# A change to a kernel

A Trainium2 kernel in raw Bass. Each change is traced through the code before it is run; then its result is given, and at the end why.

## The inputs

From the reference program:

~~~python
D_MODEL = 1024
BATCH = 1
SEQ = 1024
DEPTH = 1
DA_HEADS = 4
DA_HALF = 64
DA_VDIM = 2 * DA_HALF
DA_WIDTH = DA_HEADS * DA_VDIM
ROPE_THETA = 500000.0
ROPE_DIM = DA_HALF // 4
QBLK = 128
RET_HEADS = 4
RET_KDIM = 128
RET_VDIM = 128
RET_WIDTH = RET_HEADS * RET_VDIM
RET_THETA = 10000.0
RCHUNK = 128
SPLIT_SIZES = [DA_WIDTH, DA_WIDTH, DA_WIDTH,
               RET_HEADS * RET_KDIM, RET_HEADS * RET_KDIM, RET_WIDTH, RET_WIDTH,
               D_MODEL, D_MODEL]
IN_COLS = sum(SPLIT_SIZES)
N_GROUPS = 4
EXPERTS_PER_GROUP = 8
N_EXPERTS = N_GROUPS * EXPERTS_PER_GROUP
TOP_K = 2
EXPERT_FF = 512
MOE_BLOCK = 128
EPS = 1e-6
kernel_name = "hybrid_diffattn_retention_hiermoe"
_drawn_inputs = setup_inputs
def setup_inputs(seed: int = 0) -> dict:
    key = jax.random.key(seed)
    ks = jax.random.split(key, 24)
    nrm = lambda k, shape, fan: jax.random.normal(k, shape, jnp.float32) * fan ** -0.5
    gain = lambda k, shape: 1.0 + 0.02 * jax.random.normal(k, shape, jnp.float32)
    L = DEPTH
    x = jax.random.normal(ks[0], (BATCH, SEQ, D_MODEL), jnp.float32)
    offsets = jax.random.randint(ks[1], (BATCH, 1), 0, 1024, jnp.int32)
    positions = (offsets + jnp.arange(SEQ, dtype=jnp.int32)[None, :]).astype(jnp.int32)
    return {
        "x": x,
        "positions": positions,
        "norm1_g": gain(ks[2], (L, D_MODEL)),
        "w_in": nrm(ks[3], (L, D_MODEL, IN_COLS), D_MODEL),
        "q_norm_g": gain(ks[4], (L, DA_HALF)),
        "k_norm_g": gain(ks[5], (L, DA_HALF)),
        "lambda_q1": 0.1 * jax.random.normal(ks[6], (L, DA_HALF), jnp.float32),
        "lambda_k1": 0.1 * jax.random.normal(ks[7], (L, DA_HALF), jnp.float32),
        "lambda_q2": 0.1 * jax.random.normal(ks[8], (L, DA_HALF), jnp.float32),
        "lambda_k2": 0.1 * jax.random.normal(ks[9], (L, DA_HALF), jnp.float32),
        "diff_subln_g": gain(ks[10], (L, DA_VDIM)),
        "ret_gn_g": gain(ks[11], (L, RET_WIDTH)),
        "ret_gn_b": 0.02 * jax.random.normal(ks[12], (L, RET_WIDTH), jnp.float32),
        "w_branch_a": nrm(ks[13], (L, DA_WIDTH, D_MODEL), DA_WIDTH),
        "w_branch_b": nrm(ks[14], (L, RET_WIDTH, D_MODEL), RET_WIDTH),
        "w_out": nrm(ks[15], (L, D_MODEL, D_MODEL), D_MODEL),
        "norm2_g": gain(ks[16], (L, D_MODEL)),
        "w_group_router": nrm(ks[17], (L, D_MODEL, N_GROUPS), D_MODEL),
        "b_group_router": 0.01 * jax.random.normal(ks[18], (L, N_GROUPS), jnp.float32),
        "w_expert_router": nrm(ks[19], (L, D_MODEL, N_EXPERTS), D_MODEL),
        "b_expert_router": 0.01 * jax.random.normal(ks[20], (L, N_EXPERTS), jnp.float32),
        "w_gate": nrm(ks[21], (L, N_EXPERTS, D_MODEL, EXPERT_FF), D_MODEL),
        "w_up": nrm(ks[22], (L, N_EXPERTS, D_MODEL, EXPERT_FF), D_MODEL),
        "w_down": nrm(ks[23], (L, N_EXPERTS, EXPERT_FF, D_MODEL), EXPERT_FF),
    }
def setup_inputs(seed=0):
    import zlib
    import numpy as np
    out = dict(_drawn_inputs(seed))
    spreads = {}
    factors = {'q_norm_g': 3.25,
     'k_norm_g': 2.864,
     'lambda_q1': 2.716,
     'lambda_k2': 7.36,
     'diff_subln_g': 9.941,
     'ret_gn_g': 15.885,
     'ret_gn_b': 15.703,
     'b_group_router': 12.827,
     'b_expert_router': 14.238,
     'norm2_g': 4.525}
    for name, (base, spread) in spreads.items():
        noise = np.random.default_rng([zlib.crc32(name.encode()), seed]).standard_normal(out[name].shape)
        drawn = base * np.exp(spread * noise) if base else spread * noise
        out[name] = __import__('jax').numpy.asarray(drawn.astype(out[name].dtype))
    for name, factor in factors.items():
        out[name] = (out[name] * factor).astype(out[name].dtype)
    return out
~~~

## The kernel

This version passes the check below. Parts that the changes do not touch are left out, as marked.

~~~python
from contextlib import ExitStack
import math
import numpy as np
import concourse.bass as bass
from concourse import mybir
ALU = mybir.AluOpType
ACT = mybir.ActivationFunctionType
AX_X = mybir.AxisListType.X
F32 = mybir.dt.float32
F32R = mybir.dt.float32r
I32 = mybir.dt.int32
BF16 = mybir.dt.bfloat16
DS = bass.ds
P = 128
# ... lines 15 to 20 left out
N_EXP = 32
# ... lines 22 to 26 left out
DMA = 16
# ... lines 28 to 31 left out
def expert_at(j):
    return j % N_GROUPS * 8 + j // N_GROUPS
def use_of(e, c):
    if c < 4:
        return max(6 * e - 2, 0) + c
    return min(6 * e + 8, 6 * N_EXP - 2) + c - 4
PIECES = sorted((use_of(e, c), e, c) for e in range(N_EXP) for c in range(6))
assert [q for q, _, _ in PIECES] == list(range(6 * N_EXP))
# ... lines 40 to 82 left out
def decoder_layer(nc, T):
    with ExitStack() as ctx:
# ... lines 85 to 91 left out
        def sb(name, shape, dt=F32, at=None):
            size = int(np.prod(shape[1:])) * mybir.dt.size(dt)
            return nc.alloc_sbuf_tensor_at(name, shape, dt, offset=place(size) if at is None else at)
# ... lines 95 to 98 left out
        KIB = 1024
# ... lines 100 to 119 left out
        R_HT, R_A, R_B, R_OT = place(64 * KIB), place(24 * KIB), place(32 * KIB), place(32 * KIB)
# ... lines 121 to 123 left out
        wA_in = sb("wA_in", [P, N_KD, 384], F32, at=R_A)
        wAL = sb("wAL", [P, N_KD, 384], F32R, at=R_A)
        wAH = sb("wAH", [P, N_KD, 384], F32R, at=R_A + 12 * KIB)
# ... lines 127 to 180 left out
        wC_at = [R_A, R_B]
# ... lines 182 to 196 left out
        x2T = sb("x2T", [P, 2, 4, 128], F32, at=R_A)
        x2_sq = sb("x2_sq", [P, 512], F32, at=R_A + 4 * KIB)
# ... lines 199 to 208 left out
                return nc.alloc_sbuf_tensor_at(name, shape, dt, offset=here)
            return take
        rt = region(oTH_at, oTH_end - 12 * KIB)
        consts_late.append(rt("consts_late", [P, N_CONST - LATE]))
        ssq = rt("ssq", [P, 2, 8])
        ms2 = rt("ms2", [P, 2, 8])
        rstd2 = rt("rstd2", [P, 8])
        gmax = rt("gmax", [P, 8])
        gsc = rt("gsc", [P, 4])
        gtop = rt("gtop", [P, 1])
        gneg = rt("gneg", [P, 4])
        el = rt("el", [P, 4, 8])
        vtop = rt("vtop", [P, 8, 8])
        itop = rt("itop", [P, 8], mybir.dt.uint32)
        eidx = rt("eidx", [P, 8, 2])
        posm = rt("posm", [P, 2, 32])
        pos = rt("pos", [P, 8, 2])
        wsel = rt("wsel", [P, 8, 2])
        gtf = rt("gtf", [P, 8, 2])
        cur_ids = rt("cur_ids", [P, 1], I32)
        cur_ids2 = rt("cur_ids2", [P, 1], I32)
        cur_w = rt("cur_w", [P, 1])
        cur_r = rt("cur_r", [P, 1])
        late_at = oTH_end - 12 * KIB
        before = sb("before", [P, 9, 32], F32R, at=late_at)
        count_masks = sb("count_masks", [P, 256], F32R, at=late_at + 2 * KIB)
        keyid1 = sb("keyid1", [P, 8, 2, 32], F32R, at=late_at + 4 * KIB)
        sorted3 = sb("sorted3", [P, 3, 16, 32], F32, at=late_at + 6 * KIB)
        oh = sorted3[:, 0, :, :].rearrange("p (t c) e -> p t c e", c=2)
# ... lines 238 to 244 stand in the diff
        rs = region(R_WORK + 16 * KIB, R_WORK + 20 * KIB)
        ids_rows = rs("ids_rows", [P, 256], I32)
        ids2_rows = rs("ids2_rows", [P, 256], I32)
        w_rows = rs("w_rows", [P, 256])
        r_rows = rs("r_rows", [P, 256])
        rc = region(merged_at[1] + 16 * KIB, merged_at[1] + 16 * KIB + 1152)
        counts_f = rc("counts_f", [P, 33])
        counts_i = rc("counts_i", [P, 33], I32)
        gdiff = rc("gdiff", [P, 8, 4])
        gexp = rc("gexp", [P, 8, 4])
        gsum = rc("gsum", [P, 8])
        pgrp = rc("pgrp", [P, 8])
        vdiff = rc("vdiff", [P, 8])
        vexp = rc("vexp", [P, 8])
        vden = rc("vden", [P, 8])
        ro = region(merged_at[1], merged_at[1] + 16 * KIB)
        pos_i = ro("pos_i", [P, 16], I32)
        slot_i = ro("slot_i", [P, 16], I32)
        blk_i = ro("blk_i", [P, 16], I32)
        slotf = ro("slotf", [P, 16])
        blkf = ro("blkf", [P, 16])
        key = ro("key", [P, 16])
        pick2 = [ro(f"pick2_{i}", [P, 128], F32R) for i in range(2)]
        keyid = [ro(f"keyid{i}", [P, 2, 256], F32R) for i in range(2)]
        key_w = [ro(f"key_w{i}", [P, 2, 256]) for i in range(2)]
        slot_at = [R_HT, R_HT + 16 * KIB, R_WORK, R_B, R_B + 16 * KIB, R_OT, R_OT + 16 * KIB, merged_at[1],
                   R_HT + 32 * KIB, R_HT + 48 * KIB]
        w_in6 = [sb(f"w_slot{i}", [P, 2048], F32, at=slot_at[i]) for i in range(N_SLOTS)]
# ... lines 273 to 279 stand in the diff
        hid = sb("hid", [P, 512], F32, at=R_A + 14 * KIB)
        hidH = sb("hidH", [P, 4, 128], F32R, at=R_A + 16 * KIB)
        hidL = sb("hidL", [P, 4, 128], F32R, at=R_A + 18 * KIB)
        PROJ = [psum("proj0", [P, 512]), psum("proj1", [P, 512])]
        SC = psum("scores", [P, 2, 1024])
        TB = psum("turned", [P, 512])
        OB = psum("outs", [P, 512])
        x2_dram = nc.dram_tensor("x2_rows", (1024, 1024), F32, kind="Internal").ap()
        out_rows = T["out"][0]
        w_in_v = T["w_in"][0].rearrange("(k p) c -> p k c", p=P)
        wa_v = T["w_branch_a"][0].rearrange("(k p) c -> p k c", p=P)
        wb_v = T["w_branch_b"][0].rearrange("(k p) c -> p k c", p=P)
        wo_v = T["w_out"][0].rearrange("(k p) c -> p k c", p=P)
        x_v = T["x"][0].rearrange("(i p) d -> p i d", p=P)
        out_v = T["out"][0].rearrange("(i p) d -> p i d", p=P)
        x2_v = x2_dram.rearrange("(i p) d -> p i d", p=P)
        wg_v = T["w_gate"][0].rearrange("e (p k) f -> e p (k f)", p=P)
        wu_v = T["w_up"][0].rearrange("e (p k) f -> e p (k f)", p=P)
        wd_v = T["w_down"][0].rearrange("e (p k) n -> e p (k n)", p=P)
        def bank(n):
            if n < 4:
                return SC[:, n // 2, (n % 2) * 512:(n % 2) * 512 + 512]
            return [PROJ[0], PROJ[1], TB, OB][n - 4][:, :]
        def x_bank(i, half):
            return bank(2 * half + (1 if i else 0))
        names = """pos_in late_in g1_in consts_in gains_in small_in x_in0 x_in1 x_in2 x_in3 x_sq_done x_ms_done x_rstd_done
            xn_done xT_done hH_done hL_done lam_step ang_step trig_done
            tables_made
            wA_landed wA_high wA_low wB_landed wB_high wB_low gn_landed t_free projA projB sqA_done
            vA_done ssA_done msA_done rstdA_done gainA_done normA_done ropedA qkTA qkHA scored
            negged exped sums_used probs_done aT1 aT2 pv_done o_sq o_ms o_rstd oN_done
            oTA qkS_done vg_done tanh_done cosB sinB ropedB sg_done qkTB kv_done U_done
            st_done sT_done oB bn_step bn_r onR_done gate_step gated gTB wC_landed0
            wC_landed1 wC_high wC_low oT_high oT_low gates_done ys_done sig_tanh sig_mul merged_step
# ... lines 314 to 320 stand in the diff
        FILL, ROUND = range(0, 3), range(3, 19)
        PREP_C = {3: 0, 5: 1, 6: 2}
        PREP_T = {12: 0, 15: 1, 16: 2, 17: 3}
        PREP = {3: [0, 1], 4: [2], 5: [3, 4], 6: [5], 7: [6, 7]}
        def tile_at(s):
            if s < 0:
                return None, 0, 0
            if s < 2 * N_TILES:
                return "AB"[s // N_TILES], s % N_TILES, s % N_TILES
            return "A", s - 2 * N_TILES, s - N_TILES
        def tiles_of(s, more):
            return [(None, 0, 0) if s - lag >= 2 * N_TILES and not more else tile_at(s - lag) for lag in range(4)]
        def times(eng, h, n):
            return h * n if isinstance(h, int) else eng.snap(h * n)
        def overflow(eng, block_of, first=None):
            most = eng.value_load(counts_i[0:1, 32:33], min_val=0, max_val=1024)
            with eng.If(most > BLOCK):
                if first:
                    first()
                n = eng.alloc_register()
                eng.reg_mov(n, 0)
                with eng.Fori(1, MAX_BLOCKS) as b:
                    with eng.Fori(0, N_EXP) as e:
                        held = eng.value_load(counts_i[0:1, DS(e, 1)], min_val=0, max_val=1024)
                        with eng.If(held > b * BLOCK):
                            block_of(eng.snap(n), e, b)
                            eng.reg_add(n, n, 1)
                        with eng.Else():
                            eng.nop()
                        eng.nop()
# ... lines 351 to 357 left out
        def _(sp):
# ... lines 359 to 412 left out
                if s == 9:
                    load_router()
                    sp.wait_ge(S["gates_done"], 8)
                    sp.dma_start(wD_in[0][:], wo_v[:, :, 0:512]).then_inc(S["wD_landed0"], DMA)
            sp.wait_ge(S["gates_done"], N_UNITS)
            sp.dma_start(consts_late[0][:], T["consts"][:, LATE:]).then_inc(S["late_in"], DMA)
            for j in range(4):
                sp.dma_start(x2[:, 2 * j:2 * j + 2, :], x_v[:, 2 * j:2 * j + 2, :]).then_inc(S[f"x_in{j}"], DMA)
            sp.wait_ge(S["ys_done"], N_UNITS)
            sp.dma_start(wD_in[1][:], wo_v[:, :, 512:1024]).then_inc(S["wD_landed1"], DMA)
            def load_piece(q):
                _, j, c = PIECES[q]
                e = expert_at(j)
                if q >= N_SLOTS:
                    sp.wait_ge(S["w_used"], q - N_SLOTS + 1)
                v, at = ((wg_v, wu_v)[c % 2], c // 2) if c < 4 else (wd_v, c - 4)
                sp.dma_start(w_in6[q % N_SLOTS][:], v[e][:, at * 2048:at * 2048 + 2048]).then_inc(S[f"w_land{q % N_SLOTS}"], DMA)
            sp.wait_ge(S["d_done"], 8)
            load_piece(0)
            load_piece(1)
            def store_x2(i):
                sp.wait_ge(S["x2_done"], 9 + i)
                sp.dma_start(x2_v[:, i, :], x2[:, i, :]).then_inc(S["x2_stored"], DMA)
                sp.dma_start(out_v[:, i, :], x2[:, i, :]).then_inc(S["out_stored"], DMA)
            for i in range(4):
                store_x2(i)
            load_piece(2)
            for i in range(4, N_TILES - 1):
                store_x2(i)
# ... lines 442 to 448 stand in the diff
                    sp.wait_ge(S["out_stored"], N_TILES * DMA)
                load_piece(q)
            sp.wait_ge(S["tables_done"], 2)
            def loads_again(n, e, b):
                sp.wait_ge(S["scattered"], n * DMA + DMA * N_EXP)
                for c in range(4):
                    sp.dma_start(w_in6[c][:], (wg_v, wu_v)[c % 2][e][:, (c // 2) * 2048:(c // 2) * 2048 + 2048]).then_inc(S["v_w"], DMA)
                for c in (4, 5):
                    sp.dma_start(w_in6[c][:], wd_v[e][:, (c - 4) * 2048:(c - 4) * 2048 + 2048]).then_inc(S["v_w"], DMA)
            sp.wait_ge(S["scattered"], DMA * N_EXP)
            overflow(sp, loads_again)
            sp.wait_ge(S["out_stored"], N_TILES * DMA)
        def turn_rows(pe, src_rows, dst, step, n):
            for k in range(n):
                last = pe.transpose(dst[:, k * 128:(k + 1) * 128], src_rows[:, DS(k, 128, step=step)], ident)
            return last
        def gate_up(pe, c, slot):
            for k in range(4):
                kk = (c // 2) * 4 + k
                last = split3(pe, PROJ[c % 2][:, :], (xeH[:, kk, :], xeL[:, kk, :]),
                              (w_high[slot][:, k * 512:(k + 1) * 512], w_low[slot][:, k * 512:(k + 1) * 512]),
                              kk == 0, kk == 7)
            return last
        def down(pe, c, slot):
            for k in range(2):
                kk = (c - 4) * 2 + k
                for half in range(2):
                    lo = k * 1024 + half * 512
                    last = split3(pe, SC[:, 1, half * 512:(half + 1) * 512], (hidH[:, kk, :], hidL[:, kk, :]),
# ... lines 478 to 481 left out
        def _(pe):
# ... lines 483 to 505 left out
            def head_steps(h, steps, more=True):
# ... lines 507 to 537 left out
                for s in steps:
# ... lines 539 to 552 left out
                    if u1 == "A":
# ... lines 554 to 558 left out
                        for t0 in range(0, i1 + 1, 4):
                            t1 = min(t0 + 4, i1 + 1)
                            for q_part, k_part in ((qkTH, qkTH), (qkTH, qkTL), (qkTL, qkTH)):
                                for c in range(2):
                                    r = slice(c * 64, c * 64 + 64)
                                    pe.matmul(SC[:, c, t0 * 128:t1 * 128], q_part[r, 0, :],
# ... lines 565 to 568 left out
                        for c in range(2):
                            last = pe.matmul(SC[:, c, i1 * 128:(i1 + 1) * 128], identB[:, :], causalB[:, :], start=False, stop=True)
# ... lines 571 to 732 left out
                if cnt >= 1:
                    route_half(cnt - 1)
                if cnt >= 10:
                    positions_of(cnt - 10)
                out_proj(cnt, range(5, 8))
                if cnt >= 11:
                    rows_of(cnt - 11)
            turn_half(15)
            route_half(15)
            positions_of(6)
            rows_of(5)
            positions_of(7)
            rows_of(6)
            rows_of(7)
            pe.wait_ge(S["place_step"], 24)
            pe.matmul(bank(2)[:, 0:32], count_masks[:, 128:256], before[:, 8, :], start=True, stop=True).then_inc(S["rows_mm"], 1)
            def weigh_rows():
                pe.wait_ge(S["tables_done"], 1)
                pe.wait_ge(S["route_step"], R_WEIGHTS)
                for t in range(N_TILES):
                    for c in range(2):
                        last = pe.matmul(bank(3)[:, 0:96], pick(t, c).bitcast(F32), sorted3[:, :, 2 * t + c, :],
                                         start=(t == 0 and c == 0), stop=(t == 7 and c == 1))
                last.then_inc(S["rows_mm"], 1)
            def all_tables():
                for q in range(16):
                    pe.wait_ge(S["place_step"], 24 + 5 * q + 5)
                    pe.matmul(bank(2), pick2[q % 2][:, :], keyid[q % 2][:].rearrange("p a b -> p (a b)"), start=(q == 0), stop=(q == 15)
                              ).then_inc(S["rows_mm"], 1)
# ... lines 762 to 768 stand in the diff
                    pe.wait_ge(S["w_lows"], q + 1)
                    if e == 0 and c == 0:
                        pe.wait_ge(S["x0_L"], 1)
                    if c == (2 if e == 0 else 0):
                        pe.wait_ge(S["xeL_done"], e + 1)
                    gate_up(pe, c, q % N_SLOTS).then_inc(S["w_used"], 1)
            def run_down(e):
                pe.wait_ge(S["hidL_done"], e + 1)
                pe.wait_ge(S["y_out"], e + FREE)
                if e == 0:
                    pe.wait_ge(S["rows_weighed"], 3)
                for c in (4, 5):
# ... lines 781 to 787 stand in the diff
                last.then_inc(S[done], 1)
            for e in range(N_EXP):
                pe.wait_ge(S["hid_done"], e)
                run_gate_up(e)
# ... lines 792 to 798 stand in the diff
                pe.wait_ge(S["hid_done"], e + 1)
                turn_rows(pe, hid, TB, 4, 4).then_inc(S["hidT_done"], 1)
# ... lines 801 to 807 stand in the diff
                for c in range(4):
                    gate_up(pe, c, c).then_inc(S["w_used"], 1)
                pe.wait_ge(S["hid_done"], n + (N_EXP + 1))
                turn_rows(pe, hid, TB, 4, 4).then_inc(S["hidT_done"], 1)
                pe.wait_ge(S["hidL_done"], n + (N_EXP + 1))
                for c in (4, 5):
                    down(pe, c, c).then_inc(S["w_used"], 1)
                pe.wait_ge(S["y_out"], n + (N_EXP + 1) + FREE)
            overflow(pe, block_products, all_tables)
        @block.scalar
        def _(act):
            def high(dst, src_, landed, value, done, n=1):
                act.wait_ge(landed, value)
                act.activation(dst, src_, ACT.Copy).then_inc(done, n)
            def high_C(m_value, sub, piece):
                act.wait_ge(S[f"wC_landed{sub}"], m_value)
                act.activation(wCH[sub][:, piece * 8:piece * 8 + 8, :], wC_in[sub][:, piece * 8:piece * 8 + 8, :],
                               ACT.Copy).then_inc(S["wC_high"], 1)
            def high_turned(c, th):
                act.activation(oTH[:, 2 * c:2 * c + 2, :], oT[:, 2 * c:2 * c + 2, th * 512:th * 512 + 512], ACT.Copy
                               ).then_inc(S["oT_high"], 1)
            def head_steps(h, steps, more=True):
                h8, h48, h64 = times(act, h, 8), times(act, h, 48), times(act, h, 64)
                for s in steps:
                    (u0, i0, n0), (u1, i1, n1), (u2, i2, n2), (u3, i3, n3) = tiles_of(s, more)
                    src_bank = PROJ[s % 2]
                    if u1 == "A":
                        act.wait_ge(S["qkTA"], h8 + (n1 + 1) + FREE)
                        act.activation(qkTH[:, 0:i1 + 2:i1 + 1, :], TB[:, 0:256].rearrange("p (a b) -> p a b", a=2), ACT.Copy
                                       ).then_inc(S["qkHA"], 1)
# ... lines 838 to 903 left out
                    if u1 == "A":
                        L = (i1 + 1) * 128
                        act.wait_ge(S["negged"], h8 + (n1 + 1))
                        for c in (1, 0):
                            act.activation(probs[:, c, 0:L], SC[:, c, 0:L], ACT.Exp, bias=negmax[:, c:c + 1],
# ... lines 909 to 981 left out
            for cnt in range(16):
# ... lines 983 to 989 left out
                if cnt in (9, 10):
                    high(w_high[cnt - 9][:], w_in6[cnt - 9][:], S[f"w_land{cnt - 9}"], DMA, S["w_split"])
            def high_piece(q):
                slot = q % N_SLOTS
                act.wait_ge(S[f"w_land{slot}"], DMA * (q // N_SLOTS + 1))
                act.activation(w_high[slot][:], w_in6[slot][:], ACT.Copy).then_inc(S["w_split"], 1)
            def x_scaled(turned, value, ks, count):
                act.wait_ge(S[turned], value)
                if count is not None:
                    act.wait_ge(S["xeL_done"], count)
                for k in ks:
                    act.activation(xs[:, k, :], SC[:, 0, k * 128:(k + 1) * 128], ACT.Copy, scale=g2x[:, k:k + 1]).then_inc(S["xs_done"], 1)
            def x_high(value, count=None):
                x_scaled("xeT_done", value, range(8), count)
                act.wait_ge(S["xs_done"], value * 8)
                act.activation(xeH[:], xs[:], ACT.Copy).then_inc(S["xeH_done"], 1)
            def hid_high(value):
                act.wait_ge(S["hidT_done"], value)
                act.activation(hidH[:].rearrange("p a b -> p (a b)"), TB[:, :], ACT.Copy).then_inc(S["hidH_done"], 1)
            def gate_silu(e):
                act.wait_ge(S["w_used"], use_of(e, 3) + 1)
                act.wait_ge(S["hid_done"], e)
                if e == 0:
                    act.wait_ge(S["rows_weighed"], 3)
                act.activation(silu[:], PROJ[0][:, :], ACT.Silu, scale=r_rows[:, expert_at(e):expert_at(e) + 1]).then_inc(S["silu_done"], 1)
# ... lines 1015 to 1019 left out
            for half, turned, done in ((0, "x0_T", "x0_H"), (1, "xeT_done", "xeH_done")):
# ... lines 1021 to 1023 left out
                act.activation(xeH[:, ks, :], xs[:, ks, :], ACT.Copy).then_inc(S[done], 1)
            for c in (0, 1):
                high_piece(use_of(1, c))
            for e in range(N_EXP):
                gate_silu(e)
                if e + 1 < N_EXP:
# ... lines 1030 to 1034 left out
                if e + 1 < N_EXP:
# ... lines 1036 to 1038 left out
                if e + 2 < N_EXP:
                    high_piece(use_of(e + 2, 0))
            def block_steps(n, e, b):
# ... lines 1042 to 1044 left out
                x_high(n + (N_EXP + 1))
                act.wait_ge(S["w_used"], n * 6 + (6 * N_EXP + 4))
                act.activation(silu[:], PROJ[0][:, :], ACT.Silu, scale=cur_r[:, 0:1]).then_inc(S["silu_done"], 1)
                hid_high(n + (N_EXP + 1))
                act.wait_ge(S["w_used"], n * 6 + (6 * N_EXP + 6))
                act.activation(y[:], SC[:, 1, :], ACT.Copy, scale=cur_w[:, 0:1]).then_inc(S["y_out"], 1)
            act.wait_ge(S["scattered"], DMA * N_EXP)
            overflow(act, block_steps)
        @block.gpsimd
        def _(pool):
# ... lines 1055 to 1081 left out
            def head_steps(h, steps, more=True):
                h8 = times(pool, h, 8)
                for s in steps:
# ... lines 1085 to 1091 left out
                    if u3 == "A":
                        pool.wait_ge(S["o_sq"], h8 + (n3 + 1))
                        pool.wait_ge(S["sums_used"], h * 24 + (3 * n3 + 3))
                        pool.tensor_tensor(rstd_o, ms_o, eps_o[:, i3 % 2:i3 % 2 + 1], ALU.add).then_inc(S["o_ms"], 1)
                        pool.wait_ge(S["o_ms"], h8 + (n3 + 1))
                        pool.tensor_tensor(rstd_o, rstd_o, mhalf[:, 0:1], ALU.pow).then_inc(S["o_rstd"], 1)
                    if u3 == "B":
# ... lines 1099 to 1103 left out
                        pool.tensor_tensor(onR[:], onR[:], gn_rows[:, 1, :], ALU.add).then_inc(S["gate_step"], 1)
# ... lines 1105 to 1108 left out
                    if u0 == "A":
                        pool.wait_ge(S["ssA_done"], h8 + (n0 + 1) + FREE)
                        pool.tensor_scalar(ms_qk, ms_qk, EPS, None, ALU.add).then_inc(S["msA_done"], 1)
                        pool.wait_ge(S["msA_done"], h8 + (n0 + 1))
                        pool.tensor_tensor(rstd_qk, ms_qk, mhalf[:, 0:4], ALU.pow).then_inc(S["rstdA_done"], 1)
                    if h == 0 and s < 5:
                        x_powers([s + 3])
                    if u0 == "B":
                        sin = sin_t[:, i0, 8:72].unsqueeze(1).to_broadcast([P, 2, 64])
                        pool.wait_ge(S["qkS_done"], h8 * 2 + (2 * n0 + 2) + FREE)
                        pool.wait_ge(S["ropedB"], h8 * 2 + 2 * n0 + FREE)
                        pool.tensor_tensor(qkSin[:, 0:4:2, :], qkS[:, 1:4:2, :], sin, ALU.mult).then_inc(S["sinB"], 1)
                        pool.tensor_tensor(qkSin[:, 1:4:2, :], qkS[:, 0:4:2, :], sin, ALU.mult).then_inc(S["sinB"], 1)
                    if u2 == "B":
                        pool.wait_ge(S["bn_step"], h * 24 + (3 * n2 + 3))
                        pool.tensor_tensor(bstat[:, 9:10], bstat[:, 8:9], mhalf[:, 0:1], ALU.pow).then_inc(S["bn_r"], 1)
            head_steps(0, FILL)
            for h in range(N_HEADS - 1):
                head_steps(h, ROUND)
            head_steps(N_HEADS - 1, ROUND, more=False)
            pool.wait_ge(S["router_in"], 6 * DMA)
            pool.tensor_tensor(wr[:], wr[:], g2_cols[:].unsqueeze(2).to_broadcast([P, N_KD, 36]), ALU.mult).then_inc(S["wrg_done"], 1)
            pool.wait_ge(S["n2_sq"], 8)
            pool.tensor_scalar(ms2[:, 0, :], ssq[:, 0, :], EPS, None, ALU.add).then_inc(S["n2_rstd"], 1)
            pool.wait_ge(S["n2_rstd"], 1)
            for i in range(N_TILES):
                pool.wait_ge(S["n2_sq"], 9 + i)
                pool.tensor_tensor(ms2[:, 1, i:i + 1], ms2[:, 0, i:i + 1], ssq[:, 1, i:i + 1], ALU.add).then_inc(S["n2_rstd"], 1)
                pool.wait_ge(S["n2_rstd"], 2 * i + 2)
                pool.tensor_tensor(rstd2[:, i:i + 1], ms2[:, 1, i:i + 1], mhalf[:, 0:1], ALU.pow).then_inc(S["n2_rstd"], 1)
            pool.wait_ge(S["lg_done"], 16)
            pool.memset(xe[0][:], 0.0).then_inc(S["xe_zero"], 1)
            pool.wait_ge(S["xe_zero"], 1)
            pool.wait_ge(S["x2_stored"], N_TILES * DMA)
            pool.wait_ge(S["tables_done"], 1)
# ... lines 1144 to 1171 stand in the diff
                pool.sem_clear(S["idx_copied"])
                pool.sem_clear(S["cur_landed"])
                col = pool.snap(b * N_EXP + e)
                results, back = pool.snap(n + (N_EXP + 1) + FREE), pool.snap(n * DMA + DMA * (N_EXP + 1))
                pool.tensor_copy(cur_ids[:], ids_rows[:, DS(col, 1)]).then_inc(S["idx_copied"], 1)
                pool.tensor_copy(cur_ids2[:], ids2_rows[:, DS(col, 1)]).then_inc(S["idx_copied"], 1)
                pool.tensor_copy(cur_w[:], w_rows[:, DS(col, 1)]).then_inc(S["idx_copied"], 1)
                pool.tensor_copy(cur_r[:], r_rows[:, DS(col, 1)]).then_inc(S["idx_copied"], 1)
                pool.wait_ge(S["idx_copied"], 4)
# ... lines 1181 to 1187 stand in the diff
                pool.indirect_dma_start(out=xe[1][:], out_offset=None, in_=out_rows, in_offset=again,
                                        bounds_check=1023, oob_is_err=False).then_inc(S["cur_landed"], DMA)
                pool.wait_ge(S["cur_landed"], 2 * DMA)
                pool.wait_ge(S["y_out"], results)
                pool.tensor_tensor(y[:], y[:], xe[1][:], ALU.add).then_inc(S["idx_copied"], 1)
                pool.wait_ge(S["idx_copied"], 5)
                pool.indirect_dma_start(out=out_rows, out_offset=first, in_=y[:], in_offset=None,
                                        bounds_check=1023, oob_is_err=False).then_inc(S["scattered"], DMA)
                pool.wait_ge(S["scattered"], back)
            def tables_ready():
                pool.wait_ge(S["scattered"], DMA * N_EXP)
                pool.wait_ge(S["tables_done"], 6)
            overflow(pool, block_moves, tables_ready)
        @block.vector
        def _(dve):
            def low(dst, src_, high_, ready, value, done, n=1):
                dve.wait_ge(ready, value)
                dve.tensor_tensor(dst, src_, high_.bitcast(F32), ALU.subtract).then_inc(done, n)
            def low_C(value, sub, piece):
                dve.wait_ge(S["wC_high"], value)
                r = slice(piece * 8, piece * 8 + 8)
                dve.tensor_tensor(wCL[sub][:, r, :], wC_in[sub][:, r, :], wCH[sub][:, r, :].bitcast(F32), ALU.subtract
                                  ).then_inc(S["wC_low"], 1)
            def low_turned(c, th):
                tok = slice(th * 512, th * 512 + 512)
                dve.wait_ge(S["oT_high"], 4 * th + c + 1)
                dve.tensor_tensor(oTL[:, 2 * c:2 * c + 2, tok], oT[:, 2 * c:2 * c + 2, tok], oTH[:, 2 * c:2 * c + 2, :].bitcast(F32),
                                  ALU.subtract).then_inc(S["oT_low"], 1)
            def head_steps(h, steps, more=True):
                h8, h7, h24 = h * 8, h * 7, h * 24
# ... lines 1218 to 1224 left out
                for s in steps:
# ... lines 1226 to 1242 left out
                    if u0 == "A":
                        dve.wait_ge(S["sqA_done"], h8 + (n0 + 1))
                        dve.tensor_reduce(ms_qk, qkG[:].rearrange("p (g d) -> p g d", g=4), AX_X, ALU.add).then_inc(S["ssA_done"], 1)
                    if u1 == "A":
                        L = (i1 + 1) * 128
                        dve.wait_ge(S["scored"], h8 + (n1 + 1))
                        dve.tensor_reduce(negmax, SC[:, :, 0:L], AX_X, ALU.max, negate=True).then_inc(S["negged"], 1)
# ... lines 1250 to 1257 left out
                    if u2 == "B":
# ... lines 1259 to 1263 left out
                        dve.tensor_scalar(bstat[:, 8:9], bstat[:, 7:8], EPS, None, ALU.add).then_inc(S["bn_step"], 1)
                    if u1 == "B" and i1 < N_TILES - 1:
# ... lines 1266 to 1268 left out
                        else:
                            dve.wait_ge(S["U_done"], h7 + n1 + FREE)
                            dve.scalar_tensor_tensor(U[:, (i1 + 1) % 2, :], U[:, i1 % 2, :], head_c[:, 2:3], bank(2)[:, 0:128],
                                                     ALU.mult, ALU.add).then_inc(S["U_done"], 1)
# ... lines 1273 to 1277 left out
                    if u0 == "A":
# ... lines 1279 to 1293 left out
                        dve.tensor_tensor(x4[:, :, 0:16], x4[:, :, 0:16], rope_sin[:].rearrange("p g u d -> p g (u d)"), ALU.add
# ... lines 1295 to 1304 left out
                    if u0 == "B":
# ... lines 1306 to 1310 left out
                        dve.tensor_tensor(qkR[:, 1:4:2, :], qkCos[:, 1:4:2, :], qkSin[:, 1:4:2, :], ALU.add).then_inc(S["ropedB"], 1)
                        dve.wait_ge(S["tanh_done"], h8 + (n0 + 1) + FREE)
                        dve.scalar_tensor_tensor(sg[:, i0 % 4, :], sg[:, i0 % 4, :], 1.0, vg[:, i0 % 2, 128:256], ALU.add, ALU.mult
# ... lines 1314 to 1333 left out
            def mean_tile(i):
                dve.wait_ge(S["x_sq_done"], i + 1)
                dve.tensor_scalar(x_ms[:, i:i + 1], x_ss[:, i:i + 1], 1.0 / 1024, EPS, ALU.mult, ALU.add
# ... lines 1337 to 1359 left out
            angle(dve.tensor_scalar(turns[:], ang[:], 1.0 / (2 * math.pi), MAGIC, ALU.mult, ALU.add))
            angle(dve.tensor_scalar(turns[:], turns[:], -MAGIC, None, ALU.add))
            for part in TWO_PI:
                angle(dve.scalar_tensor_tensor(ang[:], turns[:], -part, ang[:], ALU.mult, ALU.add))
# ... lines 1364 to 1379 left out
            dve.tensor_reduce(lam_s, lam_prod[:], AX_X, ALU.add).then_inc(S["lam_step"], 1)
            dve.wait_ge(S["lam_step"], 3)
            dve.scalar_tensor_tensor(lam, lam_e[:, 0:1], LAM_INIT, lam_e[:, 1:2], ALU.add, ALU.subtract).then_inc(S["lam_step"], 1)
# ... lines 1383 to 1393 left out
            for s in range(N_UNITS):
# ... lines 1395 to 1410 left out
                for g in range(2):
                    dve.scalar_tensor_tensor(sig[:, g, :], sig[:, g, :], 1.0, bank(b0 + 2 + g), ALU.add, ALU.mult
                                             ).then_inc(S["merged_step"], 1)
                dve.wait_ge(S["merged_step"], 2 * s + 2)
                dve.tensor_tensor(merged[th][:, m, :], sig[:, 0, :], sig[:, 1, :], ALU.add).then_inc(S["sig_mul"], 1)
            def add_residual(n, i):
# ... lines 1417 to 1421 left out
                dve.tensor_tensor(x2[:, i, cols], bank(4 + cnt % 3), x2[:, i, cols], ALU.add).then_inc(S["x2_done"], 1)
# ... lines 1423 to 1444 left out
            def top_group(t):
                dve.wait_ge(S["lg_done"], 9 + t)
                dve.tensor_tensor(logits[:, t, :], OB[:, 36 * t:36 * t + 36], logits[:, t, :], ALU.add).then_inc(S["logit_done"], 1)
                dve.wait_ge(S["logit_done"], t + 2)
                dve.wait_ge(S["n2_rstd"], 2 * t + 3)
                route(dve.scalar_tensor_tensor(logits[:, t, :], logits[:, t, :], rstd2[:, t:t + 1], br[:], ALU.mult, ALU.add))
# ... lines 1451 to 1455 left out
                route(dve.tensor_tensor(el[:], logits[:, t, 4:36].rearrange("p (g e) -> p g e", g=4),
                                      gneg[:].unsqueeze(2).to_broadcast([P, 4, 8]), ALU.add))
            def two_experts(t):
# ... lines 1459 to 1463 left out
                route(dve.tensor_tensor(mask[:, t, :], oh[:, t, 0, :], oh[:, t, 1, :], ALU.add))
                if t == 0:
                    dve.tensor_copy(before[:, 1, :], mask[:, 0, :].bitcast(F32)).then_inc(S["before_done"], 1)
                else:
                    dve.wait_ge(S["before_done"], 2 * t)
                    dve.tensor_tensor(before[:, t + 1, :], before[:, t, :].bitcast(F32), mask[:, t, :].bitcast(F32), ALU.add
# ... lines 1470 to 1472 left out
            def place_rows(t):
                dve.wait_ge(S["pos_mm"], t + 1)
                place(dve.tensor_tensor(posm[:], oh[:, t, :, :], bank(2)[:, 0:32].unsqueeze(1).to_broadcast([P, 2, 32]), ALU.mult))
                place(dve.tensor_reduce(pos[:, t, :], posm[:], AX_X, ALU.add))
# ... lines 1477 to 1479 left out
            def low_piece(q):
                slot = q % N_SLOTS
                dve.wait_ge(S["w_split"], q + 1)
                dve.tensor_tensor(w_low[slot][:], w_in6[slot][:], w_high[slot][:].bitcast(F32), ALU.subtract).then_inc(S["w_lows"], 1)
# ... lines 1484 to 1501 left out
            def row_ids(table, rows, done):
                dve.tensor_scalar(table, rows, float(NO_ROW), None, ALU.add).then_inc(S[done], 1)
            dve.wait_ge(S["rows_mm"], 8)
            row_ids(ids_rows[:, 0:32], bank(3)[:, 0:32], "tables_done")
# ... lines 1506 to 1511 left out
            def weigh():
                dve.wait_ge(S["weight_exps"], 2)
                route(dve.tensor_reduce(gsum[:], gexp[:], AX_X, ALU.add))
                route(dve.reciprocal(pgrp[:], gsum[:]))
                route(dve.tensor_scalar(vden[:], vexp[:], 1.0, None, ALU.add))
# ... lines 1517 to 1531 left out
            def all_tables():
# ... lines 1533 to 1538 left out
                route(dve.scalar_tensor_tensor(key[:], blkf[:], 32.0, eidx[:].rearrange("p t c -> p (t c)"), ALU.mult, ALU.add))
# ... lines 1540 to 1547 left out
                    dve.tensor_scalar(pick2[q % 2][:], const("iota", 0, 128), slotf[:, q:q + 1], None, ALU.is_equal
                                      ).then_inc(S["place_step"], 1)
                    for dst, value in ((keyid[q % 2][:, 0, :], const("token_m", t, t + 1)), (keyid[q % 2][:, 1, :], gtf[:, t, c:c + 1]),
                                       (key_w[q % 2][:, 0, :], wsel[:, t, c:c + 1]), (key_w[q % 2][:, 1, :], rstd2[:, t:t + 1])):
                        dve.tensor_scalar(dst, const("iota"), key[:, q:q + 1], value, ALU.is_equal, ALU.mult).then_inc(S["place_step"], 1)
                dve.wait_ge(S["rows_mm"], 10 + 32)
                row_ids(ids_rows[:], bank(2)[:, 0:256], "tables_done")
                row_ids(ids2_rows[:], bank(2)[:, 256:512], "tables_done")
                dve.tensor_copy(w_rows[:], bank(3)[:, 0:256]).then_inc(S["tables_done"], 1)
                dve.tensor_copy(r_rows[:], bank(3)[:, 256:512]).then_inc(S["tables_done"], 1)
            def x_low(value):
                dve.wait_ge(S["xeH_done"], value)
                dve.tensor_tensor(xeL[:], xs[:], xeH[:].bitcast(F32), ALU.subtract).then_inc(S["xeL_done"], 1)
            def hidden(value):
                dve.wait_ge(S["silu_done"], value)
                dve.tensor_tensor(hid[:], silu[:], PROJ[1][:, :], ALU.mult).then_inc(S["hid_done"], 1)
            def hid_low(value):
                dve.wait_ge(S["hidH_done"], value)
                dve.tensor_tensor(hidL[:].rearrange("p a b -> p (a b)"), TB[:, :],
                                  hidH[:].rearrange("p a b -> p (a b)").bitcast(F32), ALU.subtract).then_inc(S["hidL_done"], 1)
            low_piece(2)
            for half, ready, done in ((0, "x0_H", "x0_L"), (1, "xeH_done", "xeL_done")):
                dve.wait_ge(S[ready], 1)
                ks = slice(4 * half, 4 * half + 4)
                dve.tensor_tensor(xeL[:, ks, :], xs[:, ks, :], xeH[:, ks, :].bitcast(F32), ALU.subtract).then_inc(S[done], 1)
            low_piece(3)
            weigh()
            def rows_out(e):
                dve.wait_ge(S["w_used"], use_of(e, 5) + 1)
                if e:
# ... lines 1578 to 1584 stand in the diff
            for e in range(N_EXP):
                more = e + 1 < N_EXP
                if e == 0:
                    dve.wait_ge(S["rows_mm"], 10)
                    dve.tensor_copy(r_rows[:, 0:32], bank(3)[:, 32:64]).then_inc(S["rows_weighed"], 1)
                    dve.tensor_copy(w_rows[:, 0:32], bank(3)[:, 0:32]).then_inc(S["rows_weighed"], 1)
                    row_ids(ids2_rows[:, 0:32], bank(3)[:, 64:96], "rows_weighed")
                hidden(e + 1)
                if more:
                    if e:
                        low_piece(use_of(e + 1, 0))
                    x_low(e + 2)
                    if e:
                        low_piece(use_of(e + 1, 1))
                if e:
                    rows_out(e - 1)
                hid_low(e + 1)
                if more:
                    low_piece(use_of(e + 1, 2))
                    low_piece(use_of(e + 1, 3))
                low_piece(use_of(e, 4))
                low_piece(use_of(e, 5))
            rows_out(N_EXP - 1)
            def block_lows(n, e, b):
                for c in range(6):
                    dve.wait_ge(S["v_hi"], n * 6 + (c + 1))
                    dve.tensor_tensor(w_low[c][:], w_in6[c][:], w_high[c][:].bitcast(F32), ALU.subtract).then_inc(S["v_lo"], 1)
                x_low(n + (N_EXP + 1))
                hidden(n + (N_EXP + 1))
                hid_low(n + (N_EXP + 1))
            dve.wait_ge(S["scattered"], DMA * N_EXP)
# ... lines 1616 to 1633 left out
~~~

## The check

Each version is built for the chip and then run in the instruction-level simulator with its race detector on. The run must end, and the outputs must be finite and agree with the reference within bounds. A version can fail by a data race, a semaphore race, a deadlock, NaN or inf, wrong values, a read of memory that it has not written, or a refusal by the build. The simulator fills memory that was never written with NaN and refuses most reads of bytes that still belong to an earlier tile.

## Change 1, to the kernel above

~~~diff
--- before.py
+++ after.py
@@ -238,7 +238,7 @@
         mask = sb("mask", [P, 8, 32], F32R, at=late_at + 8 * KIB)
         logits = sb("logits", [P, N_TILES, 36], F32, at=R_A + 6 * KIB)
         picks = sb("picks", [P, 8, 2, 128], F32R, at=R_A + 12 * KIB)
-        xs = sb("xs", [P, 8, 128], F32, at=late_at)
+        xs = sb("xs", [P, 8, 128], F32, at=R_A + 8 * KIB)
         y = sb("y", [P, 1024], F32, at=late_at + 4 * KIB)
         def pick(t, c):
             return picks[:, t, c, :]
@@ -273,7 +273,7 @@
         w_low = [sb(f"w_low{i}", [P, 2048], F32R, at=slot_at[i]) for i in range(N_SLOTS)]
         w_high = [sb(f"w_high{i}", [P, 2048], F32R, at=slot_at[i] + 8 * KIB) for i in range(N_SLOTS)]
         xe = [sb("xe0", [P, 1024], F32, at=R_A), sb("xe1", [P, 1024], F32, at=R_A + 20 * KIB),
-              sb("xe2", [P, 1024], F32, at=late_at + 8 * KIB)]
+              sb("xe2", [P, 1024], F32, at=late_at + 8 * KIB), sb("xe3", [P, 1024], F32, at=late_at)]
         xeH = sb("xeH", [P, 8, 128], F32R, at=R_A + 4 * KIB)
         xeL = sb("xeL", [P, 8, 128], F32R, at=R_A + 8 * KIB)
         silu = sb("silu", [P, 512], F32, at=R_A + 12 * KIB)
@@ -314,7 +314,7 @@
             wD_landed0 wD_landed1 wD_high wD_low mH mL d_done x2_done router_in wrg_done n2_sq n2_rstd x2T_done x2T_out lg_done logit_done masks_out
             route_step place_step before_done pos_mm rows_mm
             weight_exps x0_T x0_H x0_L tables_done w_land0 w_land1 w_land2 w_land3 w_land4 w_land5 w_land6 w_land7 w_land8 w_land9 w_used
-            w_split w_lows idx_copied xe_landed xeT_done xeH_done xeL_done silu_done hid_done hidT_done
+            w_split w_lows idx_copied xe_landed0 xe_landed1 xe_landed2 xe_landed3 xeT_done xeH_done xeL_done silu_done hid_done hidT_done
             hidH_done hidL_done y_out scattered x2_stored out_stored again_landed0 again_landed1 xs_done cur_landed rows_weighed head_consts xe_zero v_w v_hi v_lo""".split()
         S = {n: sem(n) for n in names}
         block = ctx.enter_context(nc.Block())
@@ -442,7 +442,7 @@
             sp.wait_ge(S["d_done"], 16)
             load_piece(3)
             store_x2(N_TILES - 1)
-            sp.wait_ge(S["xe_landed"], DMA)
+            sp.wait_ge(S["xe_landed0"], DMA)
             for q in range(4, 6 * N_EXP):
                 if q == 8:
                     sp.wait_ge(S["x2_stored"], N_TILES * DMA)
@@ -762,7 +762,7 @@
                     pe.matmul(bank(3), pick2[q % 2][:, :].bitcast(F32), key_w[q % 2][:].rearrange("p a b -> p (a b)"), start=(q == 0), stop=(q == 15)
                               ).then_inc(S["rows_mm"], 1)
             def turn_x(j):
-                turn_rows(pe, xe[j % 3], SC[:, 0, :], 8, 8).then_inc(S["xeT_done"], 1)
+                turn_rows(pe, xe[j % 4], SC[:, 0, :], 8, 8).then_inc(S["xeT_done"], 1)
             def run_gate_up(e):
                 for c in range(4):
                     q = use_of(e, c)
@@ -781,7 +781,7 @@
                     q = use_of(e, c)
                     pe.wait_ge(S["w_lows"], q + 1)
                     down(pe, c, q % N_SLOTS).then_inc(S["w_used"], 1)
-            pe.wait_ge(S["xe_landed"], DMA)
+            pe.wait_ge(S["xe_landed0"], DMA)
             for half, done in ((0, "x0_T"), (1, "xeT_done")):
                 for k in range(4 * half, 4 * half + 4):
                     last = pe.transpose(SC[:, 0, k * 128:(k + 1) * 128], xe[0][:, DS(k, 128, step=8)], ident)
@@ -792,7 +792,7 @@
                 if e == 0:
                     weigh_rows()
                 if e + 1 < N_EXP:
-                    pe.wait_ge(S["xe_landed"], (e + 2) * DMA)
+                    pe.wait_ge(S[f"xe_landed{(e + 1) % 4}"], ((e + 1) // 4 + 1) * DMA)
                     turn_x(e + 1)
                 if e:
                     run_down(e - 1)
@@ -801,7 +801,7 @@
             run_down(N_EXP - 1)
             pe.wait_ge(S["y_out"], N_EXP + FREE)
             def block_products(n, e, b):
-                pe.wait_ge(S["xe_landed"], n * DMA + DMA * (N_EXP + 1))
+                pe.wait_ge(S["xe_landed0"], n * DMA + DMA * (N_EXP // 4 + 1))
                 turn_x(0)
                 pe.wait_ge(S["xeL_done"], n + (N_EXP + 1))
                 pe.wait_ge(S["v_lo"], n * 6 + 6)
@@ -1144,28 +1144,27 @@
             def ids_of(table, j):
                 return bass.IndirectOffsetOnAxis(ap=table[:, expert_at(j):expert_at(j) + 1], axis=0)
             def gather_rows(j):
-                pool.indirect_dma_start(out=xe[j % 3][:], out_offset=None, in_=x2_dram, in_offset=ids_of(ids_rows, j),
-                                        bounds_check=1023, oob_is_err=False).then_inc(S["xe_landed"], DMA)
+                pool.indirect_dma_start(out=xe[j % 4][:], out_offset=None, in_=x2_dram, in_offset=ids_of(ids_rows, j),
+                                        bounds_check=1023, oob_is_err=False).then_inc(S[f"xe_landed{j % 4}"], DMA)
             def gather_again(j):
                 pool.wait_ge(S["xeT_done"], j + 1)
                 pool.wait_ge(S["scattered"], DMA * (j - N_GROUPS + 1))
-                pool.indirect_dma_start(out=xe[j % 3][:], out_offset=None, in_=out_rows, in_offset=ids_of(ids2_rows, j),
+                pool.indirect_dma_start(out=xe[j % 4][:], out_offset=None, in_=out_rows, in_offset=ids_of(ids2_rows, j),
                                         bounds_check=1023, oob_is_err=False).then_inc(S[f"again_landed{j % 2}"], DMA)
             def scatter_rows(j):
                 pool.wait_ge(S["y_out"], j + 1 + FREE)
                 pool.indirect_dma_start(out=out_rows, out_offset=ids_of(ids_rows, j), in_=y[:], in_offset=None,
                                         bounds_check=1023, oob_is_err=False).then_inc(S["scattered"], DMA)
             gather_rows(0)
-            pool.wait_ge(S["xe_landed"], DMA)
             gather_rows(1)
+            gather_rows(2)
+            gather_rows(3)
             pool.wait_ge(S["rows_weighed"], 3)
-            pool.wait_ge(S["xe_landed"], 2 * DMA)
-            gather_rows(2)
             pool.wait_ge(S["out_stored"], N_TILES * DMA)
             for r in range(1, N_EXP + 1):
                 scatter_rows(r - 1)
-                if r + 2 < N_EXP:
-                    gather_rows(r + 2)
+                if r + 3 < N_EXP:
+                    gather_rows(r + 3)
                 if N_GROUPS <= r + 1 < N_EXP:
                     gather_again(r + 1)
             def block_moves(n, e, b):
@@ -1181,7 +1180,7 @@
                 first = bass.IndirectOffsetOnAxis(ap=cur_ids[:, 0:1], axis=0)
                 again = bass.IndirectOffsetOnAxis(ap=cur_ids2[:, 0:1], axis=0)
                 pool.indirect_dma_start(out=xe[0][:], out_offset=None, in_=x2_dram, in_offset=first,
-                                        bounds_check=1023, oob_is_err=False).then_inc(S["xe_landed"], DMA)
+                                        bounds_check=1023, oob_is_err=False).then_inc(S["xe_landed0"], DMA)
                 pool.indirect_dma_start(out=xe[1][:], out_offset=None, in_=x2_dram, in_offset=first,
                                         bounds_check=1023, oob_is_err=False).then_inc(S["cur_landed"], DMA)
                 pool.wait_ge(S["cur_landed"], DMA)
@@ -1578,7 +1577,7 @@
                     dve.wait_ge(S["scattered"], DMA * e)
                 if e >= N_GROUPS:
                     dve.wait_ge(S[f"again_landed{e % 2}"], DMA * ((e - N_GROUPS) // 2 + 1))
-                dve.scalar_tensor_tensor(y[:], SC[:, 1, :], w_rows[:, expert_at(e):expert_at(e) + 1], xe[e % 3][:], ALU.mult, ALU.add
+                dve.scalar_tensor_tensor(y[:], SC[:, 1, :], w_rows[:, expert_at(e):expert_at(e) + 1], xe[e % 4][:], ALU.mult, ALU.add
                                          ).then_inc(S["y_out"], 1)
             for c in (0, 1):
                 low_piece(use_of(1, c))
~~~

### Trace

1. Hunks in order.
   - `xs` moves from `late_at` to `R_A + 8 * KIB`, 4 KiB.
   - `xe` gains a fourth buffer at `late_at`, 4 KiB.
   - `xe_landed` splits into `xe_landed0..3`.
   - SP's wait before piece 4 moves to `xe_landed0`.
   - `turn_x` indexes `j % 4`; the first PE wait moves to `xe_landed0`.
   - The PE loop waits on `xe_landed{(e + 1) % 4}` at `((e + 1) // 4 + 1) * DMA`.
   - `block_products` waits on `xe_landed0` at `n * DMA + DMA * 9`.
   - Pool: both gathers use `j % 4`. Gathers 0 to 3 are issued at once, and two `xe_landed` waits go. `gather_rows(2)` moves ahead of the `rows_weighed` wait. The loop prefetches `r + 3`.
   - `block_moves` increments `xe_landed0`.
   - `rows_out` reads `xe[e % 4]`.

2. Map of R_A (24 KiB) in the expert phase: `xe0` 0-4, `xeH` 4-8, `xeL` 8-12, `silu` 12-14, `hid` 14-16, `hidH` 16-18, `hidL` 18-20, `xe1` 20-24. The new `xs` is exactly `xeL`. Both have shape [P, 8, 128] in 4-byte elements, so `xeL = xs - xeH` becomes an in-place elementwise operation with identical addresses. `tensor_tensor` has no 2-port mode, and each element is read where it is written. The subtraction itself is sound.

3. Can ACT write the next `xs` while PE still reads `xeL`? `x_scaled` first runs `act.wait_ge(S[turned], value)` with `xeT_done`. On PE, `run_gate_up(e)` precedes `turn_x(e + 1)`, which raises `xeT_done` to e + 2. The Trainium skill (TensorE page) states that matmuls start and complete in program order, so reaching e + 2 means every gate/up matmul of expert e has read `xeL`. For e = 0 that value is 2, for e = 15 it is 17, and for e = 30 it is 32. For expert 0 the halves `ks` are disjoint, with the second under its own `xeT_done`. In an overflow block, `x_high(n + 33)` waits on the turn that follows the earlier block's products. This aliasing is ordered.

4. What held R_A + 8..12 KiB before the first `xs` write? `x2T` ends at 4 KiB, `x2_sq` at 6, and `logits` takes 8 * 36 * 4 = 1152 bytes from 6 KiB. `picks` starts at 12 KiB and takes 8 KiB. None touches 8-12 KiB. Lines 199 to 208 are left out, so other tenants cannot be checked. The first `xs` write follows `x0_T`, hence gather 0, hence `tables_done` 1 and all earlier DVE and PE work behind it.

5. Ring arithmetic. `gather_rows(r + 3)` lands in slot (r - 1) % 4. At r = 1 that is gather 4 into slot 0, behind `scatter_rows(0)`, which waits `y_out` for tile 0. `rows_out(0)` has by then read `xe[0]`. At r = 15, gather 18 uses slot 2 after tile 14 is out. At r = 28, gather 31 uses slot 3 after tile 27. `gather_again(r + 1)` targets a slot whose transpose has finished, through `xeT_done`. Reuse in the steady loop holds.

6. Semaphore counts. Tile 1 waits `xe_landed1` >= 16, tile 4 `xe_landed0` >= 32, and tile 31 `xe_landed3` >= 128. Each slot receives 8 gathers, so slot 0 ends at 128 and the overflow wait of 144 + 16n matches. With one semaphore per slot, and the next gather of a slot issued only after the earlier tile is finished, concurrent gathers 0 to 3 do not blend their partial increments. The removed waits are therefore covered for counting.

7. Those removed and moved waits must also be checked against memory. Map of the late region: `before` takes 9 * 32 * 4 = 1152 bytes from `late_at`; `count_masks` +2..3 KiB; `keyid1` +4..6 KiB; `sorted3` takes 3 * 16 * 32 * 4 = 6144 bytes from +6, so +6..12 KiB; `mask` +8..9 KiB. `xe2` is +8..12 KiB and the new `xe3` is +0..4 KiB.

8. Is `gather_rows(2)` free to write +8..12 KiB that early? Parts 1 and 2 of `sorted3` occupy +8..10 and +10..12 KiB. `weigh_rows` on PE reads all three parts through `sorted3[:, :, 2 * t + c, :]`, after `pe.wait_ge(S["route_step"], R_WEIGHTS)`, and increments `rows_mm` to 10. DVE then waits `rows_mm` 10 before incrementing `rows_weighed`. Before the change, Pool ran `pool.wait_ge(S["rows_weighed"], 3)` and only then `gather_rows(2)`, so the PE read was finished. Now gather 2 stands above that wait.

9. What remains before gather 2 on Pool: `lg_done` 16, `xe_zero`, `x2_stored`, and `tables_done` 1. DVE gives `tables_done` 1 after `rows_mm` 8. `weigh_rows` is the tenth increment, and runs on PE inside e = 0 after `run_gate_up(0)`. It waits `tables_done` 1, not `xe_landed2`. The indirect DMA writing `xe[2]` and the PE reads of `sorted3[:, 1:3]` thus have no order in either direction: PE first waits `xe_landed2` at e = 1, after its reads. The writes that fill those parts are in left-out lines, but the PE reads are printed. The valid rows of gather 2 write whole 4 KiB partition rows, covering both parts. This is an unordered pair on every schedule.

10. Does `gather_rows(3)` have a second case? It writes +0..4 KiB. PE reads `count_masks[:, 128:256]` (+2.5..3 KiB) and `before[:, 8, :]` (bytes 1024 to 1152) in the count matmul, whose increment is the ninth of `rows_mm`: eight from `rows_of`, then this one, then `weigh_rows` as tenth. `tables_done` 1 needs only `rows_mm` 8. No printed wait on Pool reaches the ninth. The former tenant `xs` was written after `x0_T`, which follows that matmul on PE. Gather 3 has lost that chain, so it is a second unordered read and write, though with a narrower time window.

11. Gather 1 into R_A + 20..24 KiB: `picks` ends at 20 KiB, so the two do not meet. Issuing it without waiting for gather 0 is harmless on the printed lines.

12. Weighing: the `xs` and `xeL` aliasing, the four-slot ring and the split counts hold. The early prefetch of tile 2 into bytes still serving as `sorted3` has lost its only guard, `rows_weighed`, and tile 3 into `late_at` is not ordered with the count matmul. Wrong weights or wrong rows could follow, but the detector should report the unordered accesses first. The likely report is either gather 3 against the count matmul or gather 2 against the use of `sorted3`, both data races.

Verdict before the run: it fails with a data race (chance of passing: 3 in 100).

### Result

The version failed with a data race.

~~~text
RaceCondition: Single-core race (core 0)
WRITE(xe3_216) without proper synchronization with prior op READ(count_masks_150) which is PE instruction #4248, but this WRITE is only synchronized with PE instructions through #4247. The current op is SDMA packets on SWDGE queue 0 (qPoolDynamic) engines 0,1,2,3,4,5,6,7,8,9,10,11,12,13,14,15 (#3 on engine 0).
Prior Instruction I-6184 :  PE Matmult wait:S[place_step]>=24 out=[dt.float32@scores_set+1024:[[2048, 128], [1, 32]]] in=[dt.float32r@before_149_set+256:[[288, 128], [1, 32]], dt.float32r@count_masks_150_set+128:[[256, 128], [1, 128]]] start_tensor_calc=True stop_tensor_calc=True tile_size=(128, 128) tile_position=(0, 0)  update:S[rows_mm]++1
Current Instruction I-12690 :  PL DMACopy out=[dt.float32@xe3_216_set:[[1024, 128], [1, 1024]]] in=[dt.float32@x2_rows_set:[[1024, 1024], [1, 1024]], dt.int32@ids_rows_158_set+24:[[256, 128], [1, 1]], R[Pool_val_1023_12688]] queue=qPoolDynamic mode=Copy oob_is_err=False cce_op=AluOpType.bypass single_packet=False ant_dge_precooked=False  update:S[xe_landed3]+=16
~~~

## Trying a fix

Step 10 found it: the write is gather 3 into `xe3`, Pool I-12690, and PE #4248 (I-6184) is the count matmul reading `count_masks`, the ninth `rows_mm`. Step 8's unguarded gather 2 is the same slip. Both gathers need `rows_weighed` 3, which follows `rows_mm` 10.

~~~diff
--- before.py
+++ after.py
@@ -1158,7 +1158,7 @@
             gather_rows(0)
             gather_rows(1)
+            pool.wait_ge(S["rows_weighed"], 3)
             gather_rows(2)
             gather_rows(3)
-            pool.wait_ge(S["rows_weighed"], 3)
             pool.wait_ge(S["out_stored"], N_TILES * DMA)
             for r in range(1, N_EXP + 1):
~~~

DVE raises `rows_weighed` only after `rows_mm` 10, which follows the count matmul and the `sorted3` reads on PE, so both gathers come after them. No deadlock: the weighing needs neither tile, and PE first waits on `xe_landed2` at e = 1. The ring, the counts and the `xs` aliasing trace sound. What is left is an unprinted use of `late_at` or R_A, or stale values in rows of `xe3` that no index fills. Chance of passing: 88 in 100.

The patched version passed the check.

The run confirms that both early gathers are now ordered; the patched version was not run on a chip. The patch cures the fault and keeps the ring. It gives up issuing gathers 2 and 3 ahead of the weighing. "Both gathers need `rows_weighed` 3" is too strong: on the printed lines gather 3 needs only the ninth `rows_mm`, so a Pool wait for that count could stand before it alone. No run tested the `xs` hunk alone.

## Why change 1 failed

The deciding rule comes from code and message: a DMA that writes bytes must be ordered after their last reader, here by a wait. In the passing kernel `xs` stood at `late_at`, and ACT wrote it after `x0_T`, behind the count matmul on PE's in-order queue. The Trainium skill's overview calls unsynchronised access to the same memory a real hazard, so a chip is exposed. The window of gather 2 against `weigh_rows` is likely the wider one.

The trace in hindsight. Step 10 decided it with "No printed wait on Pool reaches the ninth", and it holds; so do steps 8 and 9 on gather 2. The count of eight increments from `rows_of` rested on left-out lines, and the message agrees with it; "a narrower time window" was a guess. Step 4 rested on unseen tenants of R_A + 8 to 12 KiB, and its list is incomplete: the printed `wA_in` and `wAL` start at R_A and, with `N_KD` of 8, fill 12 KiB each, so they do hold those bytes earlier in the kernel. The fault does not turn on them. The message does not name gather 2 over `sorted3`, and the patched version does not have that fault, since `rows_weighed` now precedes the gather. The patched version keeps the `xs` on `xeL` aliasing, the four slots, the split counts and the dropped wait between gathers 0 and 1, so those doubts are settled for the simulator on the paths that the run executed.

To carry over. When a prefetch is hoisted above a wait or its buffer is placed on new bytes, list the last readers and writers of those bytes and check that the waits still ahead of the DMA reach each one, directly or through a chain of waits.
